# Macaron transformer block with convolution, differential attention and adaptive modulation

A Trainium2 kernel in Tile, and a series of changes to it. Each change is traced through the code, then its result is given.

The kernel runs a feed-forward half step, a mixer that joins a depthwise convolution with differential attention, and a second feed-forward half step over 256 rows of width 2048. Weights stream by `nc.sync.dma_start` into four `raw` slots; `parts` splits most weight blocks into `F32R` tiles `hi` and `lo` (`m_last` also uses `split_act`), and three matmuls per product accumulate in PSUM banks. The modulation columns `gs`, `sh` and `gt` come from `ada_chunk`, which multiplies a `wada` block by `crow` on the Vector engine and is drawn from generators between weight blocks. Activations, sums and split results rotate through the `big` and `tmp` pools. Dependences on tiles order the engines, and `need`, or `next(late)` in `first_front`, makes the code write a modulation column before any line that reads it.

## The inputs

The reference program's inputs, by name, type and shape:

~~~text
x: float32 [1, 256, 2048]
c: float32 [1, 2048]
w_ada: float32 [1, 2048, 18432]
b_ada: float32 [1, 18432]
g_pre: float32 [1, 3, 2048]
g_post: float32 [1, 3, 2048]
w_ffn1_gate: float32 [1, 2048, 5632]
w_ffn1_up: float32 [1, 2048, 5632]
w_ffn1_down: float32 [1, 5632, 2048]
w_in: float32 [1, 2048, 5120]
b_in_conv: float32 [1, 2048]
w_dw: float32 [1, 31, 1024]
b_dw: float32 [1, 1024]
conv_ln_g: float32 [1, 1024]
conv_ln_b: float32 [1, 1024]
lam_q1: float32 [1, 64]
lam_k1: float32 [1, 64]
lam_q2: float32 [1, 64]
lam_k2: float32 [1, 64]
subln_g: float32 [1, 128]
w_out: float32 [1, 2048, 2048]
w_ffn2_gate: float32 [1, 2048, 5632]
w_ffn2_up: float32 [1, 2048, 5632]
w_ffn2_down: float32 [1, 5632, 2048]
~~~

## The kernel

This version passes the check below.

~~~python
import math
from contextlib import ExitStack
import concourse.bass as bass
import concourse.tile as tile
from concourse import mybir
from concourse.masks import make_identity
from concourse._compat import with_exitstack
F32 = mybir.dt.float32
F32R = mybir.dt.float32r
AF = mybir.ActivationFunctionType
ALU = mybir.AluOpType
AX = mybir.AxisListType
PSUM = bass.MemoryType.PSUM
P = 128
D = 2048
S = 256
NT = S // P
NK = D // P
DFF = 5632
NFF = DFF // P
CW = 1024
NC_ = CW // P
KW = 31
NH = 8
DH = 64
EPS = 1e-6
NEG = -1e30
LAM_INIT = 0.8 - 0.6 * math.exp(-0.3 * 0)
SCALE = DH ** -0.5
NMOD = 9
C_C = 0
C_BADA = C_C + NK
C_GPRE = C_BADA + NMOD * NK
C_GPOST = C_GPRE + 3 * NK
C_BIN = C_GPOST + 3 * NK
C_WDW = C_BIN + 2 * NC_
C_BDW = C_WDW + NC_ * KW
C_LNG = C_BDW + NC_
C_LNB = C_LNG + NC_
C_SUB = C_LNB + NC_
C_END = C_SUB + 1
FF_GROUPS = [(0, 12), (12, 24), (24, 36), (36, 44)]
NF = (24, 2, 6)
HM, HC, HV = 4, 3, 2
SET = (6, 2, 6)
CUTS = (4, 8, 12, NK)
EVERY1 = 1.1
TAPS = (3, 3, 3, 3)
MIXC = 2
LATE = 1.4
LEAD = 2
FLIP = 1
LASTC = 3
N_LAST = 2
RAW = 4
HI = 3
TMP = 4
BIG = 43
@with_exitstack
def block_kernel(ctx: ExitStack, tc: tile.TileContext, x, cols, lamv, wada,
                 wk1, wgu1, wd1, wkc, wqk, wv, wo, wk2, wgu2, wd2, out):
    nc = tc.nc
    pool = lambda name, bufs, **k: ctx.enter_context(tc.tile_pool(name=name, bufs=bufs, **k))
    cp = pool("const", 1)
    rawp = pool("raw", RAW)
    hip = pool("hi", HI)
    lop = pool("lo", HI)
    bp = pool("big", BIG)
    tp = pool("tmp", TMP)
    sp = pool("small", 4)
    ps = pool("ps", 8, space=PSUM)
    n_name = [0]
    def nm(s):
        n_name[0] += 1
        return f"{s}_{n_name[0]}"
    def bank():
        return ps.tile([P, 512], F32, tag="ps", name=nm("ps"))
    def big(dt=F32):
        return bp.tile([P, 512], dt, tag="big", name=nm("big"))
    def tmp(dt=F32):
        return tp.tile([P, 512], dt, tag="tmp", name=nm("tmp"))
    def small(n, tag):
        return sp.tile([P, n], F32, tag=tag, name=nm(tag))
    par = cp.tile([P, C_END], F32, tag="par", name="par")
    nc.sync.dma_start(par, cols)
    xt = [cp.tile([P, D], F32, tag=f"x{t}", name=f"x{t}") for t in range(NT)]
    for u in range(2):
        for t in range(NT):
            cs = slice(u * 1024, (u + 1) * 1024)
            nc.sync.dma_start(xt[t][:, cs], x[t * P:(t + 1) * P, cs])
    ident = cp.tile([P, P], F32, tag="ident", name="ident")
    make_identity(nc, ident)
    csil = cp.tile([P, NK], F32, tag="csil", name="csil")
    nc.scalar.activation(csil, par[:, C_C:C_C + NK], AF.Silu)
    for m in (1, 4, 7):
        c0 = C_BADA + m * NK
        nc.vector.tensor_scalar(out=par[:, c0:c0 + NK], in0=par[:, c0:c0 + NK], scalar1=1.0, scalar2=None,
                                op0=ALU.add)
    crow = cp.tile([P, D], F32, tag="crow", name="crow")
    gs = cp.tile([P, 3 * NK], F32, tag="gs", name="gs")
    sh = cp.tile([P, 3 * NK], F32, tag="sh", name="sh")
    gt = cp.tile([P, 3 * NK], F32, tag="gt", name="gt")
    def rows_of(col4):
        b = bank()
        for j in range(4):
            nc.tensor.transpose(b[:, j * P:(j + 1) * P], col4[:, j:j + 1].broadcast_to([P, P]), ident)
        return b
    last_dve = [None]
    def behind_dve(f, *a):
        with tc.issue_after(last_dve[0].ins):
            return f(*a)
    begin = tc.manual_schedule(engines={mybir.EngineType.DVE, mybir.EngineType.Activation})
    begin.__enter__()
    for u in range(4):
        last_dve[0] = nc.vector.tensor_copy(crow[:, u * 512:(u + 1) * 512], rows_of(csil[:, u * 4:(u + 1) * 4]))
    fill = []
    n_fill = [0]
    def load(src):
        raw = rawp.tile([P, 2048], F32, tag="raw", name=nm("raw"))
        nc.sync.dma_start(raw, src)
        return raw
    def parts(src):
        raw = load(src)
        hi = hip.tile([P, 2048], F32R, tag="hi", name=nm("hi"))
        nc.scalar.copy(hi, raw)
        lo = lop.tile([P, 2048], F32R, tag="lo", name=nm("lo"))
        ins = nc.vector.tensor_tensor(out=lo, in0=raw, in1=hi.bitcast(F32), op=ALU.subtract)
        if fill:
            with tc.issue_after(ins.ins):
                for f in fill[:2 * n_fill[0]]:
                    f()
            del fill[:2 * n_fill[0]]
        return hi, lo
    def split_act(v, w=512):
        hi = big(F32R)
        nc.scalar.copy(hi[:, :w], v[:, :w])
        lo = big(F32R)
        nc.vector.tensor_tensor(out=lo[:, :w], in0=v[:, :w], in1=hi[:, :w].bitcast(F32),
                                op=ALU.subtract)
        return hi, lo
    def ada_chunk(m, kt):
        raw = load(wada[m * NK + kt])
        acc = small(1, "acc")
        nc.vector.scalar_tensor_tensor(out=raw, in0=raw, scalar=1.0, in1=crow, op0=ALU.mult, op1=ALU.mult,
                                       accum_out=acc)
        l, kind = divmod(m, 3)
        c0 = l * NK + kt
        bias = par[:, C_BADA + m * NK + kt:C_BADA + m * NK + kt + 1]
        if kind == 0:
            nc.vector.tensor_tensor(out=sh[:, c0:c0 + 1], in0=acc, in1=bias, op=ALU.add)
        else:
            dst, g = (gs, C_GPRE) if kind == 1 else (gt, C_GPOST)
            nc.vector.scalar_tensor_tensor(out=dst[:, c0:c0 + 1], in0=acc, scalar=bias,
                                           in1=par[:, g + c0:g + c0 + 1], op0=ALU.add, op1=ALU.mult)
    def rsqrt_of(ss, n, width, mul):
        red = small(width, f"rs{width}")
        nc.vector.reduce_sum(red, ss, axis=AX.X)
        return rsqrt_tail(red, n, width, mul)
    def rsqrt_tail(red, n, width, mul):
        k = 1.0 / (mul * mul)
        nc.vector.tensor_scalar(out=red, in0=red, scalar1=k / n, scalar2=k * EPS,
                                op0=ALU.mult, op1=ALU.add)
        sq = small(width, f"sq{width}")
        nc.scalar.activation(sq, red, AF.Sqrt)
        r = small(width, f"ri{width}")
        nc.vector.reciprocal(r, sq)
        return r
    def pre_norm(l, xn, h, kt):
        b = bank()
        for t in range(NT):
            src = xn[t][kt // 4]
            o = (kt % 4) * P
            nc.tensor.transpose(b[:, t * P:(t + 1) * P], src[:, o:o + P], ident)
        v = tmp()
        c = l * NK + kt
        if l and kt % 2 == 0:
            nc.vector.tensor_scalar(out=v[:, :S], in0=b[:, :S], scalar1=gs[:, c:c + 1],
                                    scalar2=sh[:, c:c + 1], op0=ALU.mult, op1=ALU.add)
        else:
            nc.scalar.activation(v[:, :S], b[:, :S], AF.Identity, bias=sh[:, c:c + 1], scale=gs[:, c:c + 1])
        both = big(F32R)
        nc.scalar.copy(both[:, :S], v[:, :S])
        last_dve[0] = nc.vector.tensor_tensor(out=both[:, S:], in0=v[:, :S], in1=both[:, :S].bitcast(F32),
                                              op=ALU.subtract)
        h.append(both)
    cols512 = lambda a, u: a[:, u * 512:(u + 1) * 512]
    def sum_sq(a, out_):
        j = tmp()
        nc.scalar.activation(j, a, AF.Square, accum_out=out_)
    def normed(t, ss):
        r = rsqrt_of(ss, D, 1, 1.0)
        row = []
        for u in range(4):
            b = big()
            if u % 2:
                nc.scalar.activation(b, cols512(xt[t], u), AF.Copy, scale=r)
            else:
                i = nc.vector.tensor_scalar(out=b, in0=cols512(xt[t], u), scalar1=r, scalar2=None, op0=ALU.mult)
                if u == 0:
                    last_dve[0] = i
            row.append(b)
        return row
    def close(t, y, ss, mul, final):
        ry = rsqrt_of(ss[t], D, 1, mul)
        ssx = small(4, f"ssx{t}")
        for u in range(4):
            xs = cols512(xt[t], u)
            o = tmp() if final else xs
            nc.vector.scalar_tensor_tensor(out=o, in0=y[t][u], scalar=ry, in1=xs, op0=ALU.mult, op1=ALU.add)
            if final:
                nc.sync.dma_start(out[t * P:(t + 1) * P, u * 512:(u + 1) * 512], o)
            else:
                sum_sq(xs, ssx[:, u:u + 1])
        return None if final else normed(t, ssx)
    last_mm = [None]
    def mm3(o, a, b, first, last):
        (ah, al), (bh, bl) = a, b
        nc.tensor.matmul(o, ah, bh, start=first, stop=False)
        nc.tensor.matmul(o, ah, bl, start=False, stop=False)
        last_mm[0] = nc.tensor.matmul(o, al, bh, start=False, stop=last)
    def behind(f, *a):
        with tc.issue_after(last_mm[0].ins):
            f(*a)
    def s_tile(src, h):
        b = bank()
        wh, wl = parts(src)
        for kt in range(NK):
            ws = slice(kt * P, (kt + 1) * P)
            mm3(b[:, :S], (wh[:, ws], wl[:, ws]), (h[kt][:, :S], h[kt][:, S:]), kt == 0, kt == NK - 1)
        return b
    class Front:
        def __init__(self, w, h, n):
            self.w, self.h, self.n = w, h, n
            self.per = 2048 // (2 * n * P)
            self.sum = None
        def step(self, kt, first, last):
            n, per = self.n, self.per
            if first:
                self.banks = [bank() for _ in range(n)]
            if kt % per == 0:
                self.wh, self.wl = parts(self.w[kt // per])
            hh, hl = self.h[kt][:, :S], self.h[kt][:, S:]
            for half in range(2):
                o = (kt % per) * 2 * n * P + half * n * P
                for j in range(n):
                    ws = slice(o + j * P, o + (j + 1) * P)
                    b = self.banks[j][:, half * S:(half + 1) * S]
                    nc.tensor.matmul(b, self.wh[:, ws], hh, start=first and half == 0, stop=False)
                    nc.tensor.matmul(b, self.wh[:, ws], hl, start=False, stop=False)
                    last_mm[0] = nc.tensor.matmul(b, self.wl[:, ws], hh, start=False,
                                                  stop=last and half == 1)
        def spill(self):
            if self.sum is None:
                self.sum = [big() for _ in range(self.n)]
                for a, b in zip(self.sum, self.banks):
                    nc.scalar.copy(a, b)
            else:
                for a, b in zip(self.sum, self.banks):
                    nc.vector.tensor_tensor(out=a, in0=b, in1=a, op=ALU.add)
        def tiles(self, j):
            b = (self.sum or self.banks)[j]
            return b[:, :S], b[:, S:]
    class MFront:
        def __init__(self, w, h, n):
            self.w, self.h, self.n = w, h, n
            self.sum = None
        def step(self, kt, first, last):
            n = self.n
            if first:
                self.banks = [[bank() for _ in range(NT)] for _ in range(n)]
            for j in range(n):
                i = kt * n + j
                if i % 4 == 0:
                    self.parts = quarters(self.w[i // 4])
                for t in range(NT):
                    m_product(self.banks[j][t], t, (self.h[kt][:, :S], self.h[kt][:, S:]), self.parts[i % 4],
                              first, last)
        def spill(self):
            if self.sum is None:
                self.sum = [[big() for _ in range(NT)] for _ in range(self.n)]
                for a, b in zip(self.sum, self.banks):
                    for t in range(NT):
                        nc.scalar.copy(a[t], b[t])
            else:
                for a, b in zip(self.sum, self.banks):
                    for t in range(NT):
                        nc.vector.tensor_tensor(out=a[t], in0=b[t], in1=a[t], op=ALU.add)
        def block(self, j):
            return (self.sum or self.banks)[j]
    def quarters(src):
        w = parts(src)
        return [tuple(p[:, j * 512:(j + 1) * 512] for p in w) for j in range(4)]
    def m_product(b, t, act, w, first, last):
        ah, al = act
        cs = slice(t * P, (t + 1) * P)
        mm3(b, (ah[:, cs], al[:, cs]), w, first, last)
    def m_unit(srcs, acts, hooks={}, last=True, banks=None, tick=lambda: None):
        first = banks is None
        banks = banks or [bank() for _ in range(NT)]
        n = 4 * len(srcs)
        for ci, s in enumerate(srcs):
            ws = quarters(s)
            for half in range(2):
                if 2 * ci + half in hooks:
                    hooks[2 * ci + half]()
                elif 2 * ci + half >= FLIP:
                    pop()
                for j in range(2):
                    k = ci * 4 + half * 2 + j
                    for t in range(NT):
                        m_product(banks[t], t, acts[k], ws[k % 4], first and k == 0, last and k == n - 1)
            tick()
        return banks
    def glu(b):
        v = tmp()
        for t in range(NT):
            o = slice(t * S, (t + 1) * S)
            nc.scalar.activation(v[:, o], b[t][:, :S], AF.Silu)
            nc.vector.tensor_tensor(out=v[:, o], in0=b[t][:, S:], in1=v[:, o], op=ALU.mult)
        return v
    left = []
    def pop():
        if left:
            left.pop(0)()
    def to_acts(v, acts):
        b = bank()
        for j in range(2):
            for t in range(NT):
                nc.tensor.transpose(b[:, j * S + t * P:j * S + (t + 1) * P],
                                    v[:, t * S + j * P:t * S + (j + 1) * P], ident)
        mh, ml = split_act(b)
        acts.extend([(mh[:, o:o + S], ml[:, o:o + S]) for o in (0, S)])
    def m_last(units, acts, after):
        ws, first = {}, {}
        banks = {}
        for i, (u, srcs, open_) in enumerate(units):
            first[u] = open_ is None
            banks[u] = open_ or [bank() for _ in range(NT)]
            ws[u] = []
            for s in srcs:
                if i == len(units) - 1:
                    ws[u] += quarters(s)
                else:
                    raw = load(s)
                    ws[u] += [split_act(raw[:, c:c + 512]) for c in range(0, 2048, 512)]
        for t in range(NT):
            for u, _, _ in units:
                n = len(ws[u])
                for k in range(n):
                    m_product(banks[u][t], t, acts[k], ws[u][k], first[u] and k == 0, k == n - 1)
                after(u, t, banks[u][t])
    def gate_row(l, u):
        return rows_of(gt[:, l * NK + 4 * u:l * NK + 4 * (u + 1)])
    def leave(blocks, acts):
        vs = []
        for i in range(len(blocks) + 1):
            def f(i=i):
                if i:
                    behind(to_acts, vs[i - 1], acts)
                if i < len(blocks):
                    vs.append(glu(blocks[i]))
            left.append(f)
    def ffn(l, h, front, facts, wgu, wd, bg, every, final):
        y = [[None] * 4 for _ in range(NT)]
        ss = [small(4, f"ssy{t}") for t in range(NT)]
        n = [0]
        def tick():
            n[0] += 1
            while n[0] >= every:
                n[0] -= every
                next(bg, None)
        xn = []
        hacts = [(a[:, :S], a[:, S:]) for a in h]
        nfb = NF[l] // 2
        for gi, (f0, f1) in enumerate(FF_GROUPS):
            end = gi == len(FF_GROUPS) - 1
            acts = facts[gi] if gi in facts else []
            for p in range(f0 // 2, f1 // 2):
                if p >= nfb:
                    v = glu(m_unit([wgu[kq, p] for kq in range(4)], hacts, tick=tick))
                    left.append(lambda v=v, acts=acts: behind(to_acts, v, acts))
                elif front:
                    v = glu(front.block(p))
                    left.append(lambda v=v, acts=acts: behind(to_acts, v, acts))
            gb = {}
            if end:
                need([(3 * l + 2, kt) for kt in range(NK)], bg)
            def evac(u, t, b):
                if gi == 0:
                    y[t][u] = big()
                    nc.scalar.copy(y[t][u], b)
                    return
                nc.vector.tensor_tensor(out=y[t][u], in0=b, in1=y[t][u], op=ALU.add)
                if end:
                    sum_sq(y[t][u], ss[t][:, u:u + 1])
                    nc.vector.tensor_tensor(out=y[t][u], in0=y[t][u], in1=gb[u], op=ALU.mult)
                if end and u == 3:
                    xn.append(close(t, y, ss, 0.5, final))
            srcs = lambda u: [wd[c, u] for c in range(f0 // 4, f1 // 4)]
            for u in range(4 - N_LAST if end else 4):
                if end:
                    gb[u] = gate_row(l, u)
                banks = m_unit(srcs(u), acts, tick=tick)
                for t in range(NT):
                    evac(u, t, banks[t])
            if end:
                for u in range(4 - N_LAST, 4):
                    gb[u] = gate_row(l, u)
                m_last([(u, srcs(u), None) for u in range(4 - N_LAST, 4)], acts, evac)
        return xn
    done = set()
    def ada_of(pairs):
        for m, kt in pairs:
            ada_chunk(m, kt)
            done.add((m, kt))
            yield
    def need(pairs, gen):
        while not all(pr in done for pr in pairs):
            next(gen)
    def first_front(xn, wk, late, bg):
        h = []
        front = [MFront(w, h, SET[0] // 2) for w in wk]
        def channels(kt):
            if kt == 0:
                behind_dve(next, late)
            else:
                next(late)
            next(late)
            pre_norm(0, xn, h, kt)
        facts = {}
        for c, (k0, k1) in enumerate(zip((0,) + CUTS, CUTS)):
            steps = [(f, kt) for f in front for kt in range(k0, k1)]
            coming = range(k1, CUTS[c + 1]) if k1 < NK else range(0)
            ahead = len(range(k0, k1)) if c == 0 else 0
            n = len(steps) - ahead
            for i, (f, kt) in enumerate(steps):
                if i < ahead:
                    channels(kt)
                j = i - ahead
                if j >= 0:
                    for k in coming[j * len(coming) // n:(j + 1) * len(coming) // n]:
                        channels(k)
                    if not coming and j % LASTC == LASTC - 1:
                        next(bg)
                f.step(kt, kt == k0, kt == k1 - 1)
                if kt == k1 - 1:
                    f.spill()
                    if k1 == NK:
                        g = front.index(f) * SET[0] // FF_GROUPS[0][1]
                        leave([f.block(j) for j in range(f.n)], facts.setdefault(g, []))
                elif k1 == NK:
                    pop()
        return h, facts
    def front_of(l, xn, wk, late):
        h = []
        front = Front(wk, h, SET[l]) if l == 1 else MFront(wk, h, SET[l] // 2)
        n_late = 0
        for i in range(NK + LEAD):
            if i < NK:
                need([(3 * l, i), (3 * l + 1, i)], late)
                pre_norm(l, xn, h, i)
            n_late += 1
            while n_late >= LATE:
                n_late -= LATE
                behind_dve(next, late, None)
            if i >= LEAD:
                front.step(i - LEAD, i == LEAD, i == NK + LEAD - 1)
        return h, front
    xn = []
    ssx = [small(4, f"ssx{t}") for t in range(NT)]
    def squares(u):
        cs = slice(u * 1024, (u + 1) * 1024)
        nc.vector.scalar_tensor_tensor(out=hip.tile([P, 2048], F32, tag="hi", name=nm("sq"))[:, :1024], in0=xt[1][:, cs],
                                       scalar=1.0, in1=xt[1][:, cs], op0=ALU.mult, op1=ALU.mult,
                                       accum_out=ssx[1][:, u:u + 1])
        for v in range(2):
            sum_sq(cols512(xt[0], 2 * u + v), ssx[0][:, 2 * u + v:2 * u + v + 1])
    for u in range(2):
        squares(u)
    xn = [normed(0, ssx[0]), normed(1, ssx[1][:, 0:2])]
    begin.__exit__(None, None, None)
    bg = ada_of([(m, kt) for m in (2, 3, 4, 5) for kt in range(NK)] + [(m, kt) for kt in range(NK) for m in (6, 7)])
    h, facts = first_front(xn, wk1, ada_of([(m, kt) for kt in range(NK) for m in (1, 0)]), bg)
    xn = ffn(0, h, None, facts, wgu1, wd1, bg, EVERY1, False)
    lv = cp.tile([P, 4, DH], F32, tag="lv", name="lv")
    nc.sync.dma_start(lv.rearrange("p a b -> p (a b)"), lamv.partition_broadcast(P))
    onesc = cp.tile([P, P], F32, tag="onesc", name="onesc")
    nc.gpsimd.memset(onesc, 1.0 / CW)
    dist = cp.tile([P, 3 * P], F32, tag="dist", name="dist")
    nc.gpsimd.iota(dist[:, 0:P], pattern=[[-1, P]], base=0, channel_multiplier=1,
                   allow_small_or_imprecise_dtypes=True)
    nc.gpsimd.iota(dist[:, P:3 * P], pattern=[[-1, 2 * P]], base=P, channel_multiplier=1,
                   allow_small_or_imprecise_dtypes=True)
    nc.scalar.activation(dist, dist, AF.Abs)
    nlam = cp.tile([P, 1], F32, tag="nlam", name="nlam")
    lprod = cp.tile([P, 2, DH], F32, tag="lprod", name="lprod")
    lred = cp.tile([P, 2], F32, tag="lred", name="lred")
    nc.vector.tensor_tensor(out=lprod, in0=lv[:, 0::2, :], in1=lv[:, 1::2, :], op=ALU.mult)
    nc.vector.reduce_sum(lred, lprod, axis=AX.X)
    nc.scalar.activation(lred, lred, AF.Exp)
    nc.vector.tensor_tensor(out=nlam, in0=lred[:, 1:2], in1=lred[:, 0:1], op=ALU.subtract)
    nc.vector.tensor_scalar(out=nlam, in0=nlam, scalar1=-LAM_INIT, scalar2=None, op0=ALU.add)
    h = []
    need([(m, kt) for m in (3, 4) for kt in range(NK)], bg)
    h, front = front_of(1, xn, wkc[0], iter(()))
    co = [big() for _ in range(NC_ // 2)]
    cot = lambda c: co[c // 2][:, (c % 2) * S:(c % 2 + 1) * S]
    vps = []
    def tap(c, j):
        w = par[:, C_WDW + c * KW + j:C_WDW + c * KW + j + 1]
        if j == 0:
            nc.vector.tensor_scalar(out=cot(c), in0=vps[c][:, 0:S], scalar1=w,
                                    scalar2=par[:, C_BDW + c:C_BDW + c + 1], op0=ALU.mult, op1=ALU.add)
        else:
            nc.vector.scalar_tensor_tensor(out=cot(c), in0=vps[c][:, j:j + S], scalar=w, in1=cot(c),
                                           op0=ALU.mult, op1=ALU.add)
    n_fill[0] = TAPS[0]
    for c in range(NC_):
        if c < NF[1]:
            ba, bgg = front.tiles(c)
        else:
            ba = s_tile(wqk[c - NF[1]], h)
            bgg = s_tile(wqk[NC_ - 2 * NF[1] + c], h)
        sg = tmp()
        nc.scalar.activation(sg[:, :S], bgg[:, :S], AF.Sigmoid,
                             bias=par[:, C_BIN + NC_ + c:C_BIN + NC_ + c + 1])
        vp = big()[:, :S + KW - 1]
        nc.gpsimd.memset(vp[:, 0:KW - 1], 0.0)
        nc.vector.scalar_tensor_tensor(out=vp[:, KW - 1:], in0=ba[:, :S],
                                       scalar=par[:, C_BIN + c:C_BIN + c + 1], in1=sg[:, :S],
                                       op0=ALU.add, op1=ALU.mult)
        vps.append(vp)
        if c % 2:
            fill += [lambda c=c_, j=j: tap(c, j) for j in range(KW) for c_ in (c - 1, c)]
    w_q, w_k = wqk[2 * (NC_ - NF[1]):], wqk[2 * (NC_ - NF[1]) + NH:]
    qk, prob, aTs = {}, {}, {}
    gsub = cp.tile([P, 1], F32, tag="gsub", name="gsub")
    nc.vector.tensor_scalar(out=gsub, in0=par[:, C_SUB:C_SUB + 1], scalar1=1.0 - LAM_INIT, scalar2=None,
                            op0=ALU.mult)
    den = cp.tile([P, NH * NT], F32, tag="den", name="den")
    def project(w, hd, i):
        if (hd // 2, i) not in qk:
            qk[hd // 2, i] = big()
        o = (hd % 2) * S
        nc.scalar.copy(qk[hd // 2, i][:, o:o + S], s_tile(w[hd], h)[:, :S])
    def softmax(hd):
        q2, k2 = qk[hd // 2, 0], qk[hd // 2, 1]
        o = (hd % 2) * S
        slope = 2.0 ** (-8.0 * (hd + 1.0) / NH)
        qts = ((0, 0, P), (1, P, 3 * P))
        p = []
        for m in range(2):
            pr = slice(m * DH, (m + 1) * DH)
            b = bank()
            for qt, c0, c1 in qts:
                nc.tensor.matmul(b[:, c0:c1], q2[pr, o + qt * P:o + (qt + 1) * P], k2[pr, o:o + c1 - c0],
                                 start=True, stop=True)
            pm = big()
            nc.vector.scalar_tensor_tensor(out=pm[:, :3 * P], in0=dist, scalar=-slope / SCALE,
                                           in1=b[:, :3 * P], op0=ALU.mult, op1=ALU.add)
            for qt, c0, c1 in qts:
                nc.gpsimd.memset(pm[0:64, c1 - 64:c1], NEG)
            p.append(pm)
        mx = small(4, "mx")
        for m in range(2):
            for qt, c0, c1 in qts:
                nc.vector.reduce_max(mx[:, 2 * qt + m:2 * qt + m + 1], p[m][:, c0:c1], axis=AX.X)
        nc.vector.tensor_scalar(out=mx, in0=mx, scalar1=-SCALE, scalar2=None, op0=ALU.mult)
        d0 = den[:, hd * NT:(hd + 1) * NT]
        d1 = small(2, "sm")
        for m, d in ((0, d0), (1, d1)):
            for qt, c0, c1 in qts:
                nc.scalar.activation(p[m][:, c0:c1], p[m][:, c0:c1], AF.Exp,
                                     bias=mx[:, 2 * qt + m:2 * qt + m + 1], scale=SCALE,
                                     accum_out=d[:, qt:qt + 1])
        f = small(2, "sf")
        nc.vector.reciprocal(f, d1)
        nc.vector.scalar_tensor_tensor(out=f, in0=f, scalar=nlam, in1=d0, op0=ALU.mult, op1=ALU.mult)
        for qt, c0, c1 in qts:
            nc.vector.scalar_tensor_tensor(out=p[0][:, c0:c1], in0=p[1][:, c0:c1], scalar=f[:, qt:qt + 1],
                                           in1=p[0][:, c0:c1], op0=ALU.mult, op1=ALU.add)
        prob[hd] = p
    def flip(hd):
        b = bank()
        for n in range(3):
            nc.tensor.transpose(b[:, n * P:(n + 1) * P], prob[hd][0][:, n * P:(n + 1) * P], ident)
        aTs[hd] = prob[hd][1]
        nc.scalar.copy(aTs[hd][:, :3 * P], b[:, :3 * P])
    v = {}
    heads = {}
    acts = []
    def values(u, hooks):
        hacts = [(h[kt][:, :S], h[kt][:, S:]) for kt in range(NK)]
        banks = m_unit([wv[kq, u] for kq in range(4)], hacts, hooks)
        for t in range(NT):
            v[t, u] = big()
            nc.scalar.copy(v[t, u], banks[t])
    def mix_values(u):
        bs = []
        sq = small(8, "rs8")
        for hp in (0, 1):
            bo = bank()
            for j in range(2):
                e = 2 * hp + j
                a = aTs[4 * u + e]
                vs = lambda t: v[t, u][:, e * P:(e + 1) * P]
                nc.tensor.matmul(bo[:, j * S:j * S + P], a[:, 0:P], vs(0), start=True, stop=True)
                nc.tensor.matmul(bo[:, j * S + P:(j + 1) * S], a[:, P:2 * P], vs(0), start=True, stop=False)
                nc.tensor.matmul(bo[:, j * S + P:(j + 1) * S], a[:, 2 * P:3 * P], vs(1), start=False, stop=True)
            o = tmp()
            nc.scalar.activation(o, bo, AF.Square)
            nc.vector.reduce_sum(sq[:, 4 * hp:4 * hp + 4], o.rearrange("p (a b) -> p a b", b=P), axis=AX.X)
            bs.append(bo)
        rd = small(8, "rd8")
        nc.vector.reciprocal(rd, den[:, 8 * u:8 * (u + 1)])
        nc.vector.tensor_tensor(out=sq, in0=sq, in1=rd, op=ALU.mult)
        nc.vector.tensor_tensor(out=sq, in0=sq, in1=rd, op=ALU.mult)
        r = rsqrt_tail(sq, P, 8, 1.0)
        nc.vector.tensor_tensor(out=r, in0=r, in1=rd, op=ALU.mult)
        for hp in (0, 1):
            on = tmp()
            nc.vector.tensor_tensor(
                out=on.rearrange("p (a b) -> p a b", b=P), in0=bs[hp].rearrange("p (a b) -> p a b", b=P),
                in1=r[:, 4 * hp:4 * hp + 4].rearrange("p (a b) -> p a b", b=1).broadcast_to([P, 4, P]),
                op=ALU.mult)
            heads[u, hp] = on
    def head_acts(u):
        for hp in (0, 1):
            b = bank()
            for n in range(4):
                nc.tensor.transpose(b[:, n * P:(n + 1) * P], heads[u, hp][:, n * P:(n + 1) * P], ident)
            ya = tmp()
            nc.scalar.activation(ya, b, AF.Copy, scale=gsub)
            yh, yl = split_act(ya)
            acts.extend([(yh[:, o:o + S], yl[:, o:o + S]) for o in (0, S)])
    for hd in range(NH):
        project(w_q, hd, 0)
        if hd >= 1:
            behind(softmax, hd - 1)
        if hd >= 2:
            behind(flip, hd - 2)
        project(w_k, hd, 1)
    n_fill[0] = TAPS[1]
    values(0, {2: lambda: behind(softmax, NH - 1), 4: lambda: behind(flip, NH - 2)})
    n_fill[0] = TAPS[2]
    values(1, {0: lambda: behind(flip, NH - 1), HM: lambda: behind(mix_values, 0)})
    behind(head_acts, 0)
    behind(mix_values, 1)
    def mean_of(acc):
        b = bank()
        nc.tensor.matmul(b[:, :S], onesc, acc[:, 0:S], start=True, stop=False)
        nc.tensor.matmul(b[:, :S], onesc, acc[:, S:2 * S], start=False, stop=True)
        return b
    def center():
        acc = tmp()
        nc.vector.tensor_tensor(out=acc, in0=co[0], in1=co[1], op=ALU.add)
        for t_ in co[2:]:
            nc.vector.tensor_tensor(out=acc, in0=acc, in1=t_, op=ALU.add)
        mu = mean_of(acc)
        for t_ in co:
            for j in range(2):
                nc.vector.tensor_tensor(out=t_[:, j * S:(j + 1) * S], in0=t_[:, j * S:(j + 1) * S],
                                        in1=mu[:, :S], op=ALU.subtract)
    conv_acts = []
    def normalize():
        acc = tmp()
        for i, t_ in enumerate(co):
            if i == 0:
                nc.scalar.activation(acc, t_, AF.Square)
            else:
                q = tmp()
                nc.scalar.activation(q, t_, AF.Square)
                nc.vector.tensor_tensor(out=acc, in0=acc, in1=q, op=ALU.add)
        vb = mean_of(acc)
        rln = tmp()
        nc.vector.tensor_scalar(out=rln[:, :S], in0=vb[:, :S], scalar1=EPS, scalar2=None, op0=ALU.add)
        nc.scalar.activation(rln[:, S:2 * S], rln[:, :S], AF.Sqrt)
        nc.vector.reciprocal(rln[:, :S], rln[:, S:2 * S])
        for i, t_ in enumerate(co):
            for j in range(2):
                c = 2 * i + j
                e = t_[:, j * S:(j + 1) * S]
                nc.vector.scalar_tensor_tensor(out=e, in0=e, scalar=par[:, C_LNG + c:C_LNG + c + 1],
                                               in1=rln[:, :S], op0=ALU.mult, op1=ALU.mult)
                nc.scalar.activation(e, e, AF.Silu, bias=par[:, C_LNB + c:C_LNB + c + 1])
            yh, yl = split_act(t_)
            conv_acts.extend([(yh[:, o:o + S], yl[:, o:o + S]) for o in (0, S)])
    y = [[None] * 4 for _ in range(NT)]
    ss = [small(4, f"ssy{t}") for t in range(NT)]
    of_heads = lambda u: [wo[2 + kq, u] for kq in range(2)]
    of_conv = lambda u: [wo[kq, u] for kq in range(2)]
    n_fill[0] = TAPS[3]
    open_ = [m_unit(of_heads(0), acts, {2: lambda: behind(head_acts, 1)}, last=False)]
    def conv_done():
        for f in fill:
            f()
        fill.clear()
        behind(center)
    open_.append(m_unit(of_heads(1), acts, {HC: conv_done}, last=False))
    open_.append(m_unit(of_heads(2), acts, {HV: lambda: behind(normalize)}, last=False))
    need([(5, kt) for kt in range(NK)], bg)
    xn = []
    gb = {}
    def mix_evac(u, t, b):
        sum_sq(b, ss[t][:, u:u + 1])
        y[t][u] = big()
        nc.vector.tensor_tensor(out=y[t][u], in0=b, in1=gb[u], op=ALU.mult)
        if u == 3:
            xn.append(close(t, y, ss, 1.0, False))
    for u in range(4):
        gb[u] = tmp()
        nc.scalar.copy(gb[u], gate_row(1, u))
        if u == 3:
            open_.append(m_unit(of_heads(u), acts, last=False))
        for _ in range(MIXC):
            next(bg, None)
        if u < 4 - N_LAST:
            m_unit(of_conv(u), conv_acts, banks=open_[u])
            for t in range(NT):
                mix_evac(u, t, open_[u][t])
    m_last([(u, of_conv(u), open_[u]) for u in range(4 - N_LAST, 4)], conv_acts, mix_evac)
    h, front = front_of(2, xn, wk2[0], bg)
    ffn(2, h, front, {}, wgu2, wd2, ada_of([(8, kt) for kt in range(NK)]), 6, True)
def _layout(i):
    import numpy as np
    c = np.ascontiguousarray
    col = lambda a: a.reshape(-1, P).T
    w_ada = i["w_ada"][0]
    b_ada = i["b_ada"][0]
    wdw = i["w_dw"][0].reshape(KW, NC_, P).transpose(2, 1, 0).reshape(P, NC_ * KW)
    cols = np.concatenate(
        [col(i["c"][0]), col(b_ada), col(i["g_pre"][0]), col(i["g_post"][0]), col(i["b_in_conv"][0]), wdw,
         col(i["b_dw"][0]), col(i["conv_ln_g"][0]), col(i["conv_ln_b"][0]), col(i["subln_g"][0])], axis=1)
    lamv = np.concatenate([i["lam_q1"][0], i["lam_k1"][0], i["lam_q2"][0], i["lam_k2"][0]])
    s_blocks = lambda w: c(w.reshape(NK, P, -1, P).transpose(2, 1, 0, 3)).reshape(-1, P, 2048)
    m_blocks = lambda w: c(w.reshape(-1, 4, P, w.shape[1] // 512, 512).transpose(0, 3, 2, 1, 4)).reshape(
        -1, w.shape[1] // 512, P, 2048)
    def front(l, a, b):
        n = SET[l]
        per = 2048 // (2 * n * P)
        sets = []
        for f in range(0, NF[l] * P, n * P):
            w = np.concatenate([a[:, f:f + n * P], b[:, f:f + n * P]], axis=1)
            sets.append(w.reshape(NK // per, per, P, 2 * n * P).transpose(0, 2, 1, 3).reshape(NK // per, P, -1))
        return c(np.stack(sets))
    def m_front(l, w):
        n = SET[l] // 2
        w = w.reshape(NK, P, -1, n, 512).transpose(2, 0, 3, 1, 4)[:NF[l] // SET[l]]
        return c(w.reshape(NF[l] // SET[l], NK * n // 4, 4, P, 512).transpose(0, 1, 3, 2, 4)).reshape(
            NF[l] // SET[l], -1, P, 2048)
    w_in = i["w_in"][0]
    pairs = lambda a, b: np.concatenate([a.reshape(D, -1, S), b.reshape(D, -1, S)], axis=2).reshape(D, -1)
    gu1 = pairs(i["w_ffn1_gate"][0], i["w_ffn1_up"][0])
    gu2 = pairs(i["w_ffn2_gate"][0], i["w_ffn2_up"][0])
    return {
        "x": c(i["x"][0]),
        "cols": c(cols),
        "lamv": c(lamv),
        "wada": c(w_ada.T).reshape(NMOD * NK, P, D),
        "wk1": m_front(0, gu1[:, :NF[0] * S]),
        "wgu1": m_blocks(gu1),
        "wd1": m_blocks(i["w_ffn1_down"][0]),
        "wkc": front(1, w_in[:, :CW], w_in[:, CW:2 * CW]),
        "wqk": s_blocks(np.concatenate([w_in[:, NF[1] * P:CW], w_in[:, CW + NF[1] * P:4 * CW]], axis=1)),
        "wv": m_blocks(w_in[:, 4 * CW:]),
        "wo": m_blocks(i["w_out"][0]),
        "wk2": m_front(2, gu2[:, :NF[2] * S]),
        "wgu2": m_blocks(gu2),
        "wd2": m_blocks(i["w_ffn2_down"][0]),
    }
def kernel(**inputs):
    import numpy as np
    import concourse.bacc as bacc
    from concourse.bass_utils import run_bass_kernel_spmd
    nc = bacc.Bacc("TRN2", target_bir_lowering=False, num_devices=1)
    arrays, args = {}, []
    for name, a in _layout({k: np.asarray(v) for k, v in inputs.items()}).items():
        arrays[f"in_{name}"] = a
        args.append(nc.dram_tensor(f"in_{name}", a.shape, mybir.dt.from_np(a.dtype), kind="ExternalInput").ap())
    args.append(nc.dram_tensor("out_0", (S, D), F32, kind="ExternalOutput").ap())
    with tile.TileContext(nc) as tc:
        block_kernel(tc, *args)
    r = run_bass_kernel_spmd(nc, [arrays], core_ids=[0])
    return r.results[0]["out_0"].reshape(1, S, D)
~~~

## The check

Each version is built for the chip and then run in the instruction-level simulator with its race detector on. The run must end, and the outputs must be finite and agree with the reference within bounds. A version can fail by a data race (a PSUM bank conflict among them), a semaphore race, a deadlock, NaN or inf, wrong values, a read of memory that it has not written, or a refusal by the build. The simulator fills memory that was never written with NaN and refuses most reads of bytes that still belong to an earlier tile. Tile gives a tile its slot at its first write; tiles of one tag take their slots in the order in which the code first writes them, while other ready work may be reordered; a deadlock over slots is found when the kernel is built.

## Change 1, to the kernel above

~~~diff
--- before.py
+++ after.py
@@ -44,7 +44,7 @@
 HM, HC, HV = 4, 3, 2
 SET = (6, 2, 6)
 CUTS = (4, 8, 12, NK)
-EVERY1 = 1.1
+EVERY1 = 1.25
 TAPS = (3, 3, 3, 3)
 MIXC = 2
 LATE = 1.4
~~~

The change raises `EVERY1` from 1.1 to 1.25, so that `tick` in the first `ffn` draws `ada_chunk` work from `bg` less often. Two things are to be checked: whether every column of `gt`, `gs` and `sh` is still written before `gate_row` or `pre_norm` reads it, and whether the `raw` loads that `need` now draws later still obtain their slots.

`bg` lists 96 chunks: 16 each for `m` = 2, 3, 4 and 5, then 32 for 6 and 7. `first_front` draws five in its last cut, at `j` = 2, 5, 8, 11 and 14. The first `ffn` ticks 12 + 12 + 36 + 16 = 76 times before its `need`, which gives 60 draws, so 65 are done against the 16 of `m` = 2. Four more ticks give 69. That exceeds the 64 that cover `m` = 3, 4 and 5, so the `need` in `front_of(1, ...)` never has to take from `iter(())`. `MIXC` adds eight, and in `front_of(2, ...)` a `need` stands before every `pre_norm`; all its pairs are in `bg`. Each column's write precedes its read in the code.

A chunk's `raw` is filled by one DMA and last touched by one `scalar_tensor_tensor` with `crow`, so its release waits for no matmul. A weight tile in `parts` is released after its subtraction, which waits for `hi` and `lo` slots. The third block back frees those, and its matmuls stand earlier in the code. No slot waits on a later load.

Verdict: it passes the check.

Result: the version passed the check.

## Change 2, on top of change 1

~~~diff
--- before.py
+++ after.py
@@ -299,7 +299,7 @@
         banks = banks or [bank() for _ in range(NT)]
         n = 4 * len(srcs)
         for ci, s in enumerate(srcs):
-            ws = quarters(s)
+            ws = quarters(load(s))
             for half in range(2):
                 if 2 * ci + half in hooks:
                     hooks[2 * ci + half]()
@@ -338,10 +338,10 @@
             banks[u] = open_ or [bank() for _ in range(NT)]
             ws[u] = []
             for s in srcs:
+                raw = load(s)
                 if i == len(units) - 1:
-                    ws[u] += quarters(s)
+                    ws[u] += quarters(raw)
                 else:
-                    raw = load(s)
                     ws[u] += [split_act(raw[:, c:c + 512]) for c in range(0, 2048, 512)]
         for t in range(NT):
             for u, _, _ in units:
~~~

The change makes `m_unit` and `m_last` call `load` themselves and pass the resulting tile to `quarters`, whose body is unchanged. Two things are to be checked: whether `parts`, which calls `load` on whatever `quarters` receives, still yields the right weights when given an SBUF tile, and whether the four `raw` slots suffice for the tiles each block now takes.

`parts` runs `raw = load(src)` with an SBUF tile as `src`, so `nc.sync.dma_start(raw, src)` copies [128, 2048] F32 into a second F32 tile of the same shape. Nothing is cast, and each partition keeps its own 2048 values. The Trainium skill's page "DMA: Bandwidth & Descriptors" states that a shared queue does not order a DMA's read after an earlier DMA's write. Here the dependence on the first tile makes the second DMA wait for the first one's completion, so `hi` and `lo` are split from the right weights.

A block in `m_unit` takes two of the four `raw` slots. The first is free once the second DMA has read it, the second after the copy and the subtraction. These wait for `hi` and `lo` slots, three each, which matmuls of the third block back free, earlier in the code. `m_last` takes two tiles for its `split_act` unit and four for its `quarters` unit; all six are released without any matmul of that call. Every slot is reused behind earlier work only.

Verdict: it passes the check.

Result: the version passed the check.

## Change 3, on top of change 1

~~~diff
--- before.py
+++ after.py
@@ -64,7 +64,6 @@
     cp = pool("const", 1)
     rawp = pool("raw", RAW)
     hip = pool("hi", HI)
-    lop = pool("lo", HI)
     bp = pool("big", BIG)
     tp = pool("tmp", TMP)
     sp = pool("small", 4)
@@ -115,22 +114,21 @@
         last_dve[0] = nc.vector.tensor_copy(crow[:, u * 512:(u + 1) * 512], rows_of(csil[:, u * 4:(u + 1) * 4]))
     fill = []
     n_fill = [0]
-    def load(src):
-        raw = rawp.tile([P, 2048], F32, tag="raw", name=nm("raw"))
-        nc.sync.dma_start(raw, src)
+    def load(src, dt=F32):
+        raw = rawp.tile([P, 2048], dt, tag="raw", name=nm("raw"))
+        nc.sync.dma_start(raw, src if dt == F32 else src.bitcast(dt))
         return raw
     def parts(src):
-        raw = load(src)
+        raw = load(src, F32R)
         hi = hip.tile([P, 2048], F32R, tag="hi", name=nm("hi"))
-        nc.scalar.copy(hi, raw)
-        lo = lop.tile([P, 2048], F32R, tag="lo", name=nm("lo"))
-        ins = nc.vector.tensor_tensor(out=lo, in0=raw, in1=hi.bitcast(F32), op=ALU.subtract)
+        nc.scalar.copy(hi, raw.bitcast(F32))
+        ins = nc.vector.tensor_tensor(out=raw, in0=raw.bitcast(F32), in1=hi.bitcast(F32), op=ALU.subtract)
         if fill:
             with tc.issue_after(ins.ins):
                 for f in fill[:2 * n_fill[0]]:
                     f()
             del fill[:2 * n_fill[0]]
-        return hi, lo
+        return hi, raw
     def split_act(v, w=512):
         hi = big(F32R)
         nc.scalar.copy(hi[:, :w], v[:, :w])
~~~

The change removes the `lo` pool, loads weights in `parts` into an `F32R` `raw` tile, and writes the low part over it in place. Two things are to be checked: whether `nc.sync.dma_start` may write an `F32R` tile from a bitcast source, and whether each `raw` slot, now held until its last matmul, is ordered after `nc.scalar.copy` and freed without deadlock.

`load(src, F32R)` makes `raw` an `F32R` tile and hands `nc.sync.dma_start` the source as `src.bitcast(dt)`, so both ends carry `F32R`. The Trainium skill's page "DMA: Bandwidth & Descriptors" says that a float32r source is read as float32, so a float32r destination always casts. It also says that a casting DMA may be issued only from GpSimd, and that this is enforced at build time. `nc.sync` is a hardware descriptor path. The `ada_chunk` loads keep the default `F32` and are accepted. The first `MFront.step` then reaches `quarters`, `parts` and this load of `wk1`, which is a cast on an engine that may not issue one.

At the second place the subtraction reads `hi`, which `nc.scalar.copy` writes from `raw`, so the overwrite follows the copy. Block 0 keeps its slot until `i` = 3 at `kt` = 1, with the two chunk loads of `channels(1)` between: three of four slots. The slots are not what decides, since the DMA is refused while the code is still being traced.

Verdict: the build refuses it.

Result: the version was refused by the build.

~~~text
ValueError: only gpsimd can initiate dmas that cast (dtypes that differ, or float32r to float32r), but attempted to cast in_=AP(tensor=DRamTensorHandle(name='in_wk1', shape=VecI64([4, 12, 128, 2048]), dtype=dt.float32r, base_partition=0, manual_sbuf_range=None, manual_base_name=None, donated_from=None), offset=0, ap=[[2048, 128], [1, 2048]], const_val=None, runtime_checks=(), dep_tracking_offset=None) to out=AP(tensor=Tile(name='raw_40_193', shape=VecI64([128, 2048]), dtype=dt.float32r, base_partition=0, manual_sbuf_range=None, manual_base_name=None, donated_from=None), offset=0, ap=[[2048, 128], [1, 2048]], const_val=None, runtime_checks=(), dep_tracking_offset=None)
  line 272, in step: self.parts = quarters(self.w[i // 4])
  line 289, in quarters: w = parts(src)
  line 122, in parts: raw = load(src, F32R)
[cut]
~~~

## Change 4, on top of change 1

~~~diff
--- before.py
+++ after.py
@@ -52,10 +52,11 @@
 FLIP = 1
 LASTC = 3
 N_LAST = 2
-RAW = 4
-HI = 3
+ANCH = 0
+RAW = 5
+HI = 4
 TMP = 4
-BIG = 43
+BIG = 46
 @with_exitstack
 def block_kernel(ctx: ExitStack, tc: tile.TileContext, x, cols, lamv, wada,
                  wk1, wgu1, wd1, wkc, wqk, wv, wo, wk2, wgu2, wd2, out):
~~~

The change raises `RAW` to 5, `HI` to 4 and `BIG` to 46, and adds a constant `ANCH` that no shown line reads. Two things are to be checked: whether the `raw`, `hi`, `lo` and `big` pools, with `const`, `tmp` and `small`, fit in one partition of SBUF, and whether each reused slot is still written only after its earlier tile's last reader.

A [128, 2048] F32 or F32R tile takes 8 KiB of a partition, and a [128, 512] one takes 2 KiB. The `const` tiles come to about 30.9 KiB: two `x` tiles and `crow` at 8 KiB each, `par` with 545 columns, and smaller ones. `RAW` gives 5 × 8 = 40 KiB. `HI` sizes two pools, `hi` and `lo`, at 4 × 8 = 32 KiB each. The Trainium skill's page "SBUF — State Buffer" puts the usable space at about 208 KiB per partition.

The pools are opened in the order `const`, `raw`, `hi`, `lo`, `big`. The first four take 30.9 + 40 + 32 + 32 = 134.9 KiB and leave about 73 KiB. `big` asks for 46 × 2 = 92 KiB, some 19 KiB more than remains, with `tmp` and `small` still to come. `big` cannot be placed.

As to reuse, the constants alter only slot counts. Each tile still has the same writer and readers, so a slot's next write would still depend on its earlier tile's last reader. `ANCH` changes no tile. The space alone decides.

Verdict: the build refuses it.

Result: the version was refused by the build.

~~~text
ValueError: Not enough space for pool "big" with 92 kb per partition, max_allocated=0 in MemoryType.SB. There was 72.90625 kb per partition left
  Pool allocated at kernel.py:64
  line 783, in kernel: block_kernel(tc, *args)
~~~
